# A change to a kernel

A Trainium2 kernel in Tile. Each change is traced through the code before it is run; then its result is given, and at the end why.

## The inputs

From the reference program:

~~~python
D_MODEL = 1024
BATCH = 1
SEQ = 256
DEPTH = 1
GRID_W = 64
CTX_LEN = 256
RET_HEADS = 8
RET_QK_DIM = 128
RET_V_DIM = 256
RET_QK = RET_HEADS * RET_QK_DIM
RET_V = RET_HEADS * RET_V_DIM
RET_CHUNK = 128
ROPE_BASE = 10000.0
CONV_DIM = D_MODEL
CONV_WIDTH = 31
N_BRANCHES = 2
N_GROUPS = 4
EXPERTS_PER_GROUP = 8
N_EXPERTS = N_GROUPS * EXPERTS_PER_GROUP
EXPERT_TOP_K = 2
EXPERT_FF = 512
LN_EPS = 1e-5
ALPHA = (2.0 * DEPTH) ** 0.25
BETA = (8.0 * DEPTH) ** -0.25
Q_OFF = 0
K_OFF = Q_OFF + RET_QK
V_OFF = K_OFF + RET_QK
G_OFF = V_OFF + RET_V
GLU_OFF = G_OFF + RET_V
GATE_OFF = GLU_OFF + 2 * CONV_DIM
IN_COLS = GATE_OFF + N_BRANCHES * D_MODEL
kernel_name = 'hybrid_retention_conformer_hmoe_block'
~~~

The reference program's inputs, by name, type and shape:

~~~text
x: float32 [1, 256, 1024]
c: float32 [1, 1024]
ctx: float32 [1, 256, 1024]
c_ctx: float32 [1024]
w_ada: float32 [1, 1024, 6144]
b_ada: float32 [1, 6144]
w_in: float32 [1, 1024, 10240]
b_in: float32 [1, 10240]
ret_decay_fwd: float32 [1, 8]
ret_decay_bwd: float32 [1, 8]
w_ret_out: float32 [1, 2048, 1024]
conv_dw: float32 [1, 31, 1024]
conv_dw_b: float32 [1, 1024]
conv_ln_g: float32 [1, 1024]
conv_ln_b: float32 [1, 1024]
w_conv_out: float32 [1, 1024, 1024]
b_conv_out: float32 [1, 1024]
w_mix_out: float32 [1, 1024, 1024]
b_mix_out: float32 [1, 1024]
ln1_g: float32 [1, 1024]
ln1_b: float32 [1, 1024]
w_router_grp: float32 [1, 1024, 4]
b_router_grp: float32 [1, 4]
w_router_exp: float32 [1, 1024, 32]
b_router_exp: float32 [1, 32]
w_exp_gate: float32 [1, 32, 1024, 512]
w_exp_up: float32 [1, 32, 1024, 512]
w_exp_down: float32 [1, 32, 512, 1024]
ln2_g: float32 [1, 1024]
ln2_b: float32 [1, 1024]
~~~

## The kernel

This version passes the check below. Parts that the changes do not touch are left out, as marked.

~~~python
import numpy as np
from contextlib import ExitStack
import concourse.bass as bass
import concourse.tile as tile
from concourse import mybir
from concourse._compat import with_exitstack
F32 = mybir.dt.float32
BF16 = mybir.dt.bfloat16
F32R = mybir.dt.float32r
I32 = mybir.dt.int32
AF = mybir.ActivationFunctionType
ALU = mybir.AluOpType
AX = mybir.AxisListType
PSUM = bass.MemoryType.PSUM
D = 1024
NT = 256
P = 128
# ... lines 18 to 20 left out
NE = 32
CAP = 64
# ... lines 23 to 38 left out
BUFS = {"W8": 4, "Q8": 3, "X8": 4, "Y8": 6, "U8": 4, "T1": 5, "b2": 2}
@with_exitstack
def tile_block(ctx, tc, a, out):
    nc = tc.nc
    V, S, G, T = nc.vector, nc.scalar, nc.gpsimd, nc.tensor
    sb = ctx.enter_context(tc.tile_pool(name="sb", bufs=1))
    dr = ctx.enter_context(tc.tile_pool(name="dr", bufs=1, space=bass.MemoryType.DRAM))
    psx = ExitStack()
    pp = psx.enter_context(tc.tile_pool(name="pp", bufs=1, space=PSUM))
# ... lines 48 to 50 left out
    def big(tag, shape, name, dt=F32):
        return sb.tile(shape, dt, tag=tag, name=name, bufs=BUFS[tag])
    def row1(name, shape=(P, NT)):
        return sb.tile(list(shape), F32, tag="T1", name=name, bufs=BUFS["T1"])
    def small(shape, name, dt=F32):
        return sb.tile([P] + list(shape), dt, name=name)
    def acc(name, shape=(P, 512)):
        return pp.tile(list(shape), F32, tag="acc", name=name, bufs=5)
    def misc(name, shape=(P, 512)):
        return pp.tile(list(shape), F32, tag="misc", name=name, bufs=3)
# ... lines 61 to 66 left out
    def bc(ap, shape):
        return ap.to_broadcast([P] + list(shape))
# ... lines 69 to 77 left out
        T.matmul(ps, st[0], mv[0], start=start, stop=False)
        T.matmul(ps, st[0], mv[1], start=False, stop=False)
        T.matmul(ps, st[1], mv[0], start=False, stop=stop)
    def keep_clock(n):
        ps = misc(f"clk{len(clk)}")
        clk.append(ps)
        for _ in range(n):
            T.matmul(ps[:, 0:P], ident, onef, start=True, stop=True)
    clk = []
    def proj_t(ps, wq, act, nk=8):
# ... lines 88 to 90 left out
    def rstd_ops(dst, var, ve, t, scale=1.0):
        ops = [lambda: V.tensor_scalar(ve, var, scale, EPS, op0=ALU.mult, op1=ALU.add),
               lambda: V.tensor_scalar(dst.bitcast(I32), ve.bitcast(I32), -0.5, float(0x5F3759DF),
                                       op0=ALU.mult, op1=ALU.add)]
        for _ in range(3):
            ops += [lambda: V.scalar_tensor_tensor(t, dst, -0.5, dst, op0=ALU.mult, op1=ALU.mult),
                    lambda: V.tensor_mul(t, t, ve),
                    lambda: V.scalar_tensor_tensor(dst, t, 1.5, dst, op0=ALU.add, op1=ALU.mult)]
        return ops
    def rstd(dst, var, n, name, fill):
        ve = sb.tile([P, n], F32, tag=f"rv{n}", name=name + "v", bufs=2)
        t = sb.tile([P, n], F32, tag=f"rt{n}", name=name + "t", bufs=2)
# ... lines 103 to 105 left out
    def load_root(name):
        root = sb.tile([P, 1], F32, tag="root", name=name, bufs=1)
        V.memset(root, 1.0)
        S.activation(root, root, AF.Sqrt)
    def rstd_pair(dst, var, name):
        ve, h, t = [sb.tile([P, 2], F32, tag=f"rp{i}", name=f"{name}_{i}", bufs=1) for i in range(3)]
        V.tensor_scalar(ve, var, EPS, None, op0=ALU.add)
        S.activation(dst, ve, AF.Sqrt)
        V.tensor_scalar(h, ve, -0.5, None, op0=ALU.mult)
# ... lines 115 to 117 left out
        V.scalar_tensor_tensor(dst, t, 1.5, dst, op0=ALU.add, op1=ALU.mult)
# ... lines 119 to 121 left out
    class Slice:
        def __init__(self, src, name):
            self.src, self.name, self.q = src, name, None
        def emit(self):
# ... lines 126 to 128 left out
            _, n1, n2 = src.shape
            q = big("Q8", [P, 2, n1, n2], self.name, F32R)
            S.activation(q[:, 0], src, AF.Copy)
            V.tensor_sub(q[:, 1], src, q[:, 0].bitcast(F32))
            self.q = (q[:, 0], q[:, 1])
    def lazy(fn, *args):
        box = []
        def get():
            if not box:
                box.append(fn(*args))
            return box[0]
        return get
    def step(mm, post=None, w=None, taps=0, wall=False):
        steps.append((mm, post, w, taps, wall))
    def pop_conv(n):
        for _ in range(min(n, len(conv_ops))):
            conv_ops.pop(0)()
# ... lines 146 to 151 left out
    def run_steps():
        for i, (mm, post, w, n, wall) in enumerate(steps):
# ... lines 154 to 168 left out
            if w is not None and side_ops:
                side_ops.pop(0)()
        steps.clear()
    ident = sb.tile([P, P], F32, name="ident")
    G.iota(ident, pattern=[[1, P]], base=0, channel_multiplier=-1, allow_small_or_imprecise_dtypes=True)
    tri = sb.tile([P, P], BF16, name="tri")
    V.tensor_scalar(tri, ident, 0.0, None, op0=ALU.is_gt)
    V.tensor_scalar(ident, ident, 0.0, None, op0=ALU.is_equal)
    V.scalar_tensor_tensor(tri, ident, float(BIG), tri, op0=ALU.mult, op1=ALU.add)
# ... lines 178 to 180 left out
    V.tensor_scalar(oner, ident, 0.0, 1.0, op0=ALU.mult, op1=ALU.add)
    onef = oner.bitcast(F32)
    zero = sb.tile([1, P], F32R, name="zero")
    V.tensor_scalar(zero, onef[0:1], 0.0, None, op0=ALU.mult)
    slot = sb.tile([P, CAP], F32, name="slot")
    G.iota(slot, pattern=[[1, CAP]], base=BIG, channel_multiplier=0, allow_small_or_imprecise_dtypes=True)
    before = sb.tile([P, 8, 8], F32, name="before")
    G.iota(before, pattern=[[-1, 8], [1, 8]], base=0, channel_multiplier=0, allow_small_or_imprecise_dtypes=True)
    V.tensor_scalar(before, before, 0.0, None, op0=ALU.is_gt)
    enum = sb.tile([P, NE], F32, name="enum")
    G.iota(enum, pattern=[[1, NE]], base=0, channel_multiplier=0, allow_small_or_imprecise_dtypes=True)
    zp = sb.tile([P, 8, NT + 2 * PAD], F32, tag="zp", name="zp", bufs=1)
# ... lines 193 to 198 left out
    for i, nm in enumerate(("ret_decay_fwd", "ret_decay_bwd")):
        gload(lgx[:, 8 * i:8 * i + 8], bass.AP(tensor=a[nm].tensor, offset=a[nm].offset, ap=[[0, P], [1, 8]]))
    def decay_rates():
        V.scalar_tensor_tensor(l1, lgx, -1.0, lgx, op0=ALU.mult, op1=ALU.max)
        S.activation(l1, l1, AF.Exp, scale=-1.0)
        V.tensor_scalar(l2, l1, 1.0, None, op0=ALU.add)
# ... lines 205 to 210 left out
        V.scalar_tensor_tensor(lg, lgx, 0.0, l1, op0=ALU.min, op1=ALU.subtract)
    pcol = sb.tile([P, 64], F32, name="pcol")
    mod = sb.tile([P, 2, 16], F32, name="mod")
    s32 = row1("s32", (P, 8, 32))
    V.memset(s32, 0.0)
    def load_cond():
        rows = row1("crow2", (16, P))
# ... lines 218 to 220 left out
        ps = misc("pps")
        T.transpose(ps[:, 0:16], rows, ident[:16, :16])
# ... lines 223 to 225 left out
    def load_params():
        rows = row1("prow", (48, P))
        load(rows[0:16], a["b_ada"][0, 0:2048].rearrange("(r c) -> r c", c=P))
        for i, nm in enumerate(("conv_dw_b", "conv_ln_g", "conv_ln_b", "b_conv_out")):
            load(rows[16 + 8 * i:24 + 8 * i], a[nm][0].rearrange("(r c) -> r c", c=P))
        return rows
    def transpose_in(src, dst, name):
        for k2 in range(4):
            ps = misc(f"{name}{k2}", (P, 2, NT))
            for kk in range(2):
                for t in range(2):
                    T.transpose(ps[:, kk, t * P:(t + 1) * P],
                                src[:, t, (2 * k2 + kk) * P:(2 * k2 + kk + 1) * P], ident)
            S.activation(dst[:, 2 * k2:2 * k2 + 2, :], ps, AF.Copy)
    def modulate(src, dst, r, k0, k1, name):
        for k in range(k0, k1):
            sh, sc = mod[:, r, k:k + 1], mod[:, r, 8 + k:9 + k]
            u = row1(f"{name}{k}")
            S.activation(dst[0][:, k, :], src[:, k, :], AF.Identity, scale=sc, bias=sh)
            if r:
                S.activation(u, src[:, k, :], AF.Identity, scale=sc, bias=sh)
            else:
                V.tensor_scalar(u, src[:, k, :], sc, sh, op0=ALU.mult, op1=ALU.add)
# ... lines 249 to 254 left out
    taps = sb.tile([P, 8, TAPS], F32, tag="wr", name="taps", bufs=1)
    xT = big("X8", [P, 8, NT], "xT")
    brow = row1("brow", (80, P))
# ... lines 258 to 266 left out
        ps, w = adas[cb], adas["w", cb, r]
# ... lines 268 to 270 left out
    def ada_row(cb):
        row = adas["r", cb] = sb.tile([P, 512], F32, tag="b2", name=f"adr{cb}", bufs=2)
        S.activation(row, adas[cb], AF.Copy)
    def ada_mod(cb):
        row = adas["r", cb]
        pt = misc(f"adt{cb}", (P, 4, P))
        for c in range(4):
            T.transpose(pt[:, c, :], row[:, c * P:(c + 1) * P], ident)
        m = mod[:, :, 4 * cb:4 * cb + 4]
        V.tensor_reduce(m.rearrange("p r c -> p c r"), pt.rearrange("p c (j r) -> p c r j", r=32)[:, :, 0:2, :],
# ... lines 281 to 287 left out
    def params():
        ps = misc("pps2")
        T.transpose(ps[:, 0:48], start["p"], ident[:48, :48])
# ... lines 291 to 295 left out
    def more_params(_):
        ps = misc("pbs")
        T.transpose(ps[:, 0:80], brow, ident[:80, :80])
        V.tensor_copy(bcol, ps[:, 0:80])
        ps = misc("pts", (P, 8, 32))
        for k in range(8):
            T.transpose(ps[:, k, 0:TAPS], crow[:, k * P:(k + 1) * P], ident[:TAPS, :TAPS])
# ... lines 303 to 320 left out
    slab = sb.tile([P, 8, NT], F32, tag="S8", name="slab", bufs=1)
    csum = slab[:, 6]
    def conv_pair(c0):
        ac = {}
        def first(ct):
            ac[ct] = slab[:, 4 + ct % 2]
            V.tensor_scalar(ac[ct], zp[:, ct, 1:1 + NT], taps[:, ct, 1:2], pcol[:, 32 + ct:33 + ct],
                            op0=ALU.mult, op1=ALU.add)
        def tap_(j, ct):
            dst = ac[ct] if j else zp[:, ct, 0:NT]
            V.scalar_tensor_tensor(dst, zp[:, ct, j:j + NT], taps[:, ct, j:j + 1], ac[ct],
                                   op0=ALU.mult, op1=ALU.add)
        pair = (c0, c0 + 1)
        conv_ops.extend(lambda ct=ct: first(ct) for ct in pair)
        for j in list(range(2, TAPS)) + [0]:
            conv_ops.extend(lambda j=j, ct=ct: tap_(j, ct) for ct in pair)
        conv_ops.append(lambda: G.tensor_add(csum, csum if c0 else zc[:, 0], zc[:, 1 if c0 == 0 else c0]))
        if c0:
            conv_ops.append(lambda: G.tensor_add(csum, csum, zc[:, c0 + 1]))
# ... lines 340 to 347 left out
    def glu(hb):
        ws = gws[hb] = [lazy(load_glu, hb, r) for r in range(2)]
        box = {}
        def mm(kq, q, between=None):
# ... lines 352 to 355 left out
            for i in range(2):
                for h in range(2):
                    if between and (i, h) in between:
                        between[(i, h)]()
                    cs = slice(256 * h + P * i, 256 * h + P * i + P)
                    for kk in range(2):
                        k = 2 * kq + kk
                        mm3(box[i][:, h], (q[0][:, kk, cs], q[1][:, kk, cs]), (ulat[0][:, k, :], ulat[1][:, k, :]),
                            False, k == 7 and h == 1)
        def post():
            for i in range(2):
                ct, ps = 2 * hb + i, box[i]
                sg = row1(f"sgz{ct}")
                S.activation(sg, ps[:, 1, :], AF.Sigmoid, bias=bcol[:, 56 + ct:57 + ct])
                V.scalar_tensor_tensor(zp[:, ct, PAD:PAD + NT], ps[:, 0, :], bcol[:, 48 + ct:49 + ct], sg,
                                       op0=ALU.add, op1=ALU.mult)
# ... lines 372 to 376 left out
        sl = gsl[hb] = [Slice(lambda kq=kq: ws[kq // 2]()[:, 2 * (kq % 2):2 * (kq % 2) + 2, :], f"qz{hb}_{kq}")
# ... lines 378 to 388 left out
    def take(g, n):
        for _ in range(n):
            next(g, None)
# ... lines 392 to 437 left out
    rope = sb.tile([P, 2, NT], F32, tag="rope", name="rope", bufs=1)
# ... lines 439 to 447 left out
    def rope_out(dst, ps, bcl, name):
        t = row1(name)
        S.activation(dst, ps, AF.Identity, bias=bcol[:, bcl:bcl + 1])
# ... lines 451 to 485 left out
    def proj_n(c0, acts, emit, name, ntap):
        ws = [lazy(load_rows, w_in, 512 * r, c0, f"{name}w{r}") for r in range(2)]
        box = {}
        def mm(kq, wq):
            if kq == 0:
                i = 2 * (len(nbias) % 2)
                nbias.append(name)
# ... lines 493 to 503 left out
        for kq in range(4):
            step(lambda q, kq=kq: mm(kq, q), post if kq == 3 else None,
                 Slice(lambda kq=kq: ws[kq // 2]()[:, 2 * (kq % 2):2 * (kq % 2) + 2, :], f"{name}q{kq}"), ntap)
# ... lines 507 to 520 left out
    def decay_a(p):
        for h in (2 * p, 2 * p + 1):
            dp = dps[h] = big("Y8", [P, 2, 4, NT], f"dp{h}")
            S.activation(dp[:, 0, 0:2], dist[:, 0], AF.Exp, scale=lg[:, h:h + 1])
            S.activation(dp[:, 1, 0:2], dist[:, 1], AF.Exp, scale=lg[:, 8 + h:9 + h])
    def decay_b(p):
        for h in (2 * p, 2 * p + 1):
            dp = dps[h]
            S.activation(dp[:, 0, 2:4], dist[:, 2], AF.Exp, scale=lg[:, h:h + 1])
            S.activation(dp[:, 1, 2:4], dist[:, 3], AF.Exp, scale=lg[:, 8 + h:9 + h])
        for h in (2 * p, 2 * p + 1):
# ... lines 532 to 534 left out
            for t in range(2):
                G.tensor_add(dp[:, 0, t, t * P:(t + 1) * P], dp[:, 0, t, t * P:(t + 1) * P], ident)
    def decay(pos_, p):
        return call(pos_, step, lambda _: decay_a(p)) + call(pos_ + 1, step, lambda _: decay_b(p))
    def scores(h):
# ... lines 540 to 547 left out
        def post():
            dp = dps[h]
            for s in range(2):
                V.scalar_tensor_tensor(dp[:, 1, 2 * s:2 * s + 2], box[s], KSCALE, dp[:, 0, 2 * s:2 * s + 2],
                                       op0=ALU.mult, op1=ALU.mult)
        step(mm, post)
    def retain(p):
# ... lines 555 to 564 left out
        def post():
            st = sb.tile([P, 4, 6], F32, tag="st", name=f"st{p}", bufs=2)
            mv = sb.tile([P, 4, 2], F32, tag="mv", name=f"mv{p}", bufs=2)
            rs = sb.tile([P, 4], F32, tag="rs", name=f"rs{p}", bufs=2)
# ... lines 569 to 573 left out
            def fill(i):
                if more:
                    more.pop(0)()
# ... lines 577 to 582 left out
            rstd(rs, mv[:, :, 1], 4, f"hn{p}", fill)
            while more:
                fill(0)
            box["n"] = mv, rs
        def post2():
            sr, (mv, rs) = srs[p], box["n"]
            for i in range(4):
                hh, t = divmod(i, 2)
                o = sr[:, 1, t, hh * NT:(hh + 1) * NT]
                V.tensor_scalar(o, box[hh][:, t], mv[:, i, 0:1], rs[:, i:i + 1], op0=ALU.subtract, op1=ALU.mult)
# ... lines 593 to 600 left out
    last = []
    def ret_t(p, c2):
        box = {}
        def mm(_):
# ... lines 605 to 607 left out
            for cc in range(2):
                for t in range(2):
                    T.transpose(ps[:, cc, t * P:(t + 1) * P],
                                srs[p][:, 1, t, (2 * c2 + cc) * P:(2 * c2 + cc + 1) * P], ident)
        def post():
            rT, ps = rTs[p], box["ps"]
            S.activation(rT[:, 0, 2 * c2:2 * c2 + 2], ps, AF.Copy)
            V.tensor_sub(rT[:, 1, 2 * c2:2 * c2 + 2], ps, rT[:, 0, 2 * c2:2 * c2 + 2].bitcast(F32))
        step(mm, post)
    def ret_out(p):
        ws = [lazy(load_rows, a["w_ret_out"][0], 512 * p, 512 * ch, f"wro{p}_{ch}") for ch in range(2)]
        for i in range(4):
# ... lines 620 to 629 left out
                    V.tensor_copy(yaT[:, 2 * i:2 * i + 2], box["ps"])
                else:
                    V.tensor_add(yaT[:, 2 * i:2 * i + 2], yaT[:, 2 * i:2 * i + 2], box["ps"])
            step(mm, post, Slice(lambda ch=ch, c2=c2: ws[ch]()[:, :, 256 * c2:256 * c2 + 256], f"qro{p}_{i}"), NTAP[5])
# ... lines 634 to 636 left out
    V.tensor_reduce(sel, ident.rearrange("p (a b) -> p b a", b=32)[:, 0:1], op=ALU.add, axis=AX.X)
    V.tensor_add(sel, sel, ident[:, 33:34])
    def ada_rest(cb):
        box = {}
        def b2(name, n=P):
            return sb.tile([n, 512], F32, tag="b2", name=f"{name}{cb}", bufs=2)
        def load_r(r):
            box[r] = load_rows(w_ada, 512 * r, 512 * cb, f"wa{cb}_{r}", "X8")
        def products():
# ... lines 646 to 651 left out
            row = box["row"] = b2("adr")
            S.activation(row, ps, AF.Copy)
            gload(row[33:34], a["b_ada"][:, 512 * cb:512 * cb + 512])
        def total():
            ps = misc(f"adb{cb}")
            T.matmul(ps[0:1], sel, box["row"], start=True, stop=True)
            box["sum"] = b2("ads", 1)
            S.activation(box["sum"], ps[0:1], AF.Copy)
# ... lines 660 to 662 left out
    def side_plan():
        rest = [ada_rest(cb) for cb in range(4, 12)]
        ops = [None] * SIDE0 + [None] * (8 * SIDE)
        for i, r in enumerate(rest):
            for j, fn in enumerate(r):
                if fn is not None:
                    n = SIDE0 + SIDE * i + j
                    while len(ops) <= n:
                        ops.append(None)
# ... lines 672 to 677 left out
    def conv_mean(_):
        while conv_ops:
            conv_ops.pop(0)()
        mu = misc("cmu")[:, 0:NT]
        T.matmul(mu, onef, csum, start=True, stop=True)
        V.scalar_tensor_tensor(zc, mu[:, None, :].to_broadcast([P, 8, NT]), -1.0 / D, zc,
                               op0=ALU.mult, op1=ALU.add)
# ... lines 685 to 692 left out
    def conv_rstd():
        crs, ve, t = row1("crs"), row1("crsv"), row1("crst")
        nbox["rs"] = crs
        def newton():
            for _ in range(3):
                G.tensor_mul(t, crs, crs)
                G.tensor_mul(t, t, ve)
                G.tensor_scalar(t, t, -0.5, 1.5, op0=ALU.mult, op1=ALU.add)
# ... lines 701 to 705 left out
    def conv_act(ct):
        def go(_):
# ... lines 708 to 710 left out
            z = row1(f"zs{ct}")
            S.activation(z, zc[:, ct], AF.Silu, scale=pcol[:, 40 + ct:41 + ct], bias=pcol[:, 48 + ct:49 + ct])
            S.activation(zT[0][:, ct], z, AF.Copy)
# ... lines 714 to 717 left out
    def gate(i, ct):
# ... lines 719 to 721 left out
        cs = slice((ct % 2) * P, (ct % 2) * P + P)
# ... lines 723 to 733 left out
        step(mm, post, Slice(lambda: gw_[i, hb]()[:, :, cs], f"qg{i}_{ct}"))
    def conv_out(ct):
# ... lines 736 to 738 left out
        cs = slice((ct % 2) * P, (ct % 2) * P + P)
# ... lines 740 to 743 left out
        def post():
# ... lines 745 to 747 left out
            V.scalar_tensor_tensor(y, box["ps"][:, 0:NT], pcol[:, 56 + ct:57 + ct], y, op0=ALU.add, op1=ALU.mult)
# ... lines 749 to 751 left out
        step(mm, post, Slice(lambda: gw_["c", hb]()[:, :, cs], f"qco{ct}"))
    def y_split(ct):
        y = sg_[ct // 4][:, 1, ct % 4]
        S.activation(ybox["y"][0][:, ct], y, AF.Copy)
# ... lines 756 to 765 left out
    def rows_load(_):
        arow_bcast(tmp[:, 1], 4)
        bcast(tmp[:, 0], a["b_mix_out"][0], D)
        arow_bcast(gtf, 10)
    def rows_load2(_):
        for q in range(2):
            ln1[q] = row1(f"ln1_{q}")
            G.memset(ln1[q], 0.0)
            for i, nm in enumerate(("ln1_g", "ln1_b")):
                gload(ln1[q][64 * i:64 * i + 33:32], a[nm].rearrange("o (c q f) -> q (o c) f", c=2, q=2)[q])
# ... lines 776 to 780 left out
    def rows_use(_):
        for t in range(2):
            V.scalar_tensor_tensor(xr[:, t], xr[:, t], ALPHA, tmp[:, 0], op0=ALU.mult, op1=ALU.add)
        G.tensor_scalar(cf[:, 0], cf[:, 0], 1.0, 1.0, op0=ALU.mult, op1=ALU.add)
# ... lines 785 to 789 left out
    gtf = sb.tile([P, D], F32, name="gtf")
# ... lines 791 to 793 left out
    def weave(main, *sides):
        at = {}
        for side in sides:
            for pos_, fn in side:
                at.setdefault(pos_, []).append(fn)
        n = 0
        for g in main:
            for _ in g:
                n += 1
                for fn in at.pop(n, []):
                    if callable(fn):
                        fn()
                    else:
                        next(fn, None)
        for pos_ in sorted(at):
            for fn in at[pos_]:
                if callable(fn):
                    fn()
                else:
                    next(fn, None)
# ... lines 814 to 823 left out
    slots = first + ["S8", "X8"] + ["Y8"] * 4 + ["U8"] + body[1:] + ["Y8"]
    while len(slots) < NCYC:
        slots += ["S8", "X8"] + ["Y8"] * 4 + body[1:] + ["Y8"]
    while len(slots) < 6 * NE - 24:
        slots += cyc
    while len(slots) < 6 * NE:
# ... lines 830 to 832 left out
    for e0 in range(0, NE, 2):
        for e in (e0, e0 + 1):
            for nm in ("gate", "up"):
                plan += [(e, nm, r) for r in range(2)]
        if e0 == 0:
            plan = [(0, "gate", 1), (0, "up", 1), (1, "gate", 1), (1, "up", 1),
                    (0, "gate", 0), (0, "up", 0), (1, "gate", 0), (1, "up", 0)]
        plan += [(e, "down", cb) for cb in range(2) for e in (e0, e0 + 1)]
# ... lines 841 to 845 left out
    def load_to(n):
        while len(wts) < min(n, len(plan)):
            i = len(wts)
            e, nm, r = plan[i]
            t = sb.tile([P, 4, 512], F32, tag=slots[i], name=f"w{nm}{e}_{r}", bufs=BUFS.get(slots[i], 1))
            if nm != "down":
                load(t, a[f"w_exp_{nm}"][0, e, 512 * r:512 * r + 512].rearrange("(p k) f -> p k f", p=P))
            elif e < NE - 2:
                t = t.rearrange("p (j c) f -> p j (c f)", j=2)
                load(t, a["w_exp_down"][0, e, 256 * r:256 * r + 256].rearrange("(p j) d -> p j d", j=2))
            else:
                ends.append((t, a["w_exp_down"][0, e].rearrange("(h p j) d -> h p j d", h=2, j=2), 512 * r))
# ... lines 858 to 862 left out
            wts[e, nm, r] = t
# ... lines 864 to 876 left out
    weave([one(gate, 0, 0), one(gate, 0, 1), one(gate, 1, 0), one(gate, 1, 1),
           one(gate, 0, 2), one(gate, 0, 3), one(gate, 1, 2), one(gate, 1, 3), ret_out(3)],
          call(1, scores, 6), call(2, scores, 7), call(4, lambda: last.append(retain(3))), call(QPOS, step, lambda _: last[0]()),
# ... lines 880 to 887 left out
    for hb in (2, 3):
        for i in range(2):
            for ct in (2 * hb, 2 * hb + 1):
                gate(i, ct)
# ... lines 892 to 901 left out
    def mix_q(cb, kq, box):
# ... lines 903 to 915 left out
        def post():
            if kq == 3:
                cs = slice(512 * cb, 512 * cb + 512)
                r_ = [sb.tile([P, 512], F32, tag="b2", name=f"r{cb}_{t}", bufs=2) for t in range(2)]
                for t in range(2):
                    V.tensor_mul(r_[t], box["ps"][t], tmp[:, 1, cs])
                    V.tensor_add(xr[:, t, cs], xr[:, t, cs], r_[t])
                    V.bn_stats(st1[:, t, cb], xr[:, t, cs])
# ... lines 924 to 927 left out
    wr = sb.tile([P, 8, 36], F32, tag="wr", name="wr", bufs=1)
    rb = small((36,), "rb")
    def router_load(_):
        wrg = row1("wrg", (P, 2, 16))
        gload(wrg, a["w_router_grp"][0].rearrange("(r p k) e -> p r (k e)", p=P, r=2))
        wre = row1("wre", (P, 2, 128))
# ... lines 934 to 936 left out
        for o, n, nm in ((0, 4, "b_router_grp"), (4, 32, "b_router_exp")):
            gload(rb[:, o:o + n], bass.AP(tensor=a[nm].tensor, offset=a[nm].offset, ap=[[0, P], [1, n]]))
# ... lines 939 to 945 left out
        ps = misc("rbias")[:, 0:72].rearrange("p (i e) -> p i e", i=2)
        T.matmul(ps, onef, wsum, start=True, stop=True)
# ... lines 948 to 952 left out
    def router_t(r, t):
# ... lines 954 to 956 left out
        ps = misc(f"ut{r}{t}", (P, 4, P))
        for k in range(4):
            T.transpose(ps[:, k], xrk[:, t, r, k], ident)
        S.activation(rtr["x"][:, 4 * r:4 * r + 4, t * P:(t + 1) * P], ps, AF.Copy)
# ... lines 961 to 966 left out
            router_t(0, t)
    L = small((2, 36), "L")
    for cb in range(2):
        box = {}
        for kq in range(4):
            mix_q(cb, kq, box)
            if cb == 0 and kq == 0:
                step(lambda _: y_split(7))
                step(rows_use)
            if cb == 0 and kq == 1:
                step(router_load)
            if cb == 1 and kq == 0:
                step(lambda _: load_to(NL[7]))
            if cb == 1 and kq == 1:
                step(router_fold)
                step(router_half)
            if cb == 1 and kq == 2:
                step(router_fold2)
                step(lambda _: load_root("root1"))
    side_plan()
    run_steps()
    assert not side_ops and not conv_ops
    load_to(NL[8])
    lns = [sb.tile([P, 512], F32R, tag="b2", name=f"lns{q}", bufs=2) for q in range(2)]
    for q in range(2):
        cs = slice(256 * q, 256 * q + 256)
        S.activation(lns[0][:, cs], ln1[q], AF.Copy)
        G.tensor_sub(lns[1][:, cs], ln1[q], lns[0][:, cs].bitcast(F32))
    xns = [big("U8", [P, 2, D], f"xn{s}", F32R).rearrange("p t (r k q) -> p t r k q", r=2, k=4) for s in "hl"]
    def xn_low(E, t, r):
        E.tensor_sub(xns[1][:, t, r], xrk[:, t, r], xns[0][:, t, r].bitcast(F32))
    mv1 = small((2, 2), "mv1")
    rs1, nb1, ng1 = small((2,), "rs1"), small((2,), "nb1"), small((2,), "ng1")
    router_t(1, 0)
    router_mm(0, 0)
    router_mm(0, 1)
    keep_clock(KC0)
    router_t(1, 1)
    router_mm(1, 0)
    keep_clock(KC1)
    router_mm(1, 1)
    keep_clock(KC2)
    for t in range(2):
        V.bn_aggr(mv1[:, t], st1[:, t])
    V.tensor_scalar(ng1, mv1[:, :, 0], -1.0, None, op0=ALU.mult)
    rstd_pair(rs1, mv1[:, :, 1], "l1")
    V.tensor_mul(nb1, ng1, rs1)
    for t in range(2):
        V.scalar_tensor_tensor(L[:, t], wsum[:, 1], ng1[:, t:t + 1], rtr["pl"][t][:, 0:36],
                               op0=ALU.mult, op1=ALU.add)
        V.scalar_tensor_tensor(L[:, t], L[:, t], rs1[:, t:t + 1], rb, op0=ALU.mult, op1=ALU.add)
    S.activation(xr[:, 0], xr[:, 0], AF.Identity, scale=rs1[:, 0:1], bias=nb1[:, 0:1])
    G.tensor_scalar(xr[:, 1], xr[:, 1], rs1[:, 1:2], nb1[:, 1:2], op0=ALU.mult, op1=ALU.add)
    for t in range(2):
        S.activation(xns[0][:, t], xrk[:, t], AF.Copy)
    xn_low(G, 0, slice(0, 2))
    lgr = L[:, :, 0:4]
    ler = L[:, :, 4:36].rearrange("p t (g j) -> p t g j", g=4)
    def rank(val, n, name):
        cmp, rk = row1(name + "c", (P, 2, 2, n, n)), small((2, n), name)
        gt, eq = cmp[:, 0], cmp[:, 1]
        vi, vj = bc(val[:, :, :, None], (2, n, n)), bc(val[:, :, None, :], (2, n, n))
        V.tensor_tensor(eq, vi, vj, op=ALU.is_equal)
        V.tensor_tensor(gt, vi, vj, op=ALU.is_gt)
        V.tensor_mul(eq, eq, bc(before[:, None, 0:n, 0:n], (2, n, n)))
        V.tensor_add(gt, gt, eq)
        V.tensor_reduce(rk, gt.rearrange("p t i j -> p t j i"), op=ALU.add, axis=AX.X)
        return rk
    og, m8 = small((2, 4), "og"), small((2, 8), "m8")
    ig4, ig = row1("ig4", (P, 2, 4, 8)), small((2, 8), "ig")
    M, W = sb.tile([P, 2, 32], BF16, name="M"), small((2, 32), "W")
    def spread(dst, v8):
        V.tensor_mul(dst.rearrange("p t (g j) -> p t g j", g=4), bc(v8[:, :, None, :], (2, 4, 8)),
                     bc(og[:, :, :, None], (2, 4, 8)))
    V.tensor_scalar(og, rank(lgr, 4, "rkg"), 1.0, None, op0=ALU.is_lt)
    V.tensor_mul(ig4, ler, bc(og[:, :, :, None], (2, 4, 8)))
    V.tensor_reduce(ig, ig4.rearrange("p t g j -> p t j g"), op=ALU.add, axis=AX.X)
    V.tensor_scalar(m8, rank(ig, 8, "rke"), 2.0, None, op0=ALU.is_lt)
    spread(M, m8)
    xn_low(V, 1, 1)
# ... lines 1047 to 1053 stand in the diff
            clk.append(pclk)
            for _ in range(n):
                T.matmul(pclk[:, 0:P], ident, onef, start=True, stop=True)
# ... lines 1057 to 1063 stand in the diff
    keep_clock2(KC4)
    ppos = bank("gu", "ppos", (P, 2, 32))
    T.matmul(ppos[:, 0], tri, M[:, 0], start=True, stop=True)
    T.matmul(ppos[:, 1], oneh, M[:, 0], start=True, stop=False)
    T.matmul(ppos[:, 1], tri, M[:, 1], start=False, stop=True)
    keep_clock2(KC3)
    pos = small((2, 32), "pos")
    def weights():
        gm, em = small((2, 1), "gm"), small((2, 1), "em")
        gs, es, sw = small((2, 1), "gs"), small((2, 1), "es"), small((2, 1), "sw")
        ge = small((2, 4), "ge")
        V.tensor_reduce(gm, lgr, op=ALU.max, axis=AX.X)
        V.tensor_sub(ge, lgr, bc(gm, (2, 4)))
        S.activation(ge, ge, AF.Exp)
        V.tensor_reduce(em, ig, op=ALU.max, axis=AX.X)
        V.tensor_sub(ig, ig, bc(em, (2, 8)))
        S.activation(ig, ig, AF.Exp)
        V.tensor_reduce(gs, ge, op=ALU.add, axis=AX.X)
        V.reciprocal(gs, gs)
        V.tensor_reduce(es, ig, op=ALU.add, axis=AX.X)
        V.reciprocal(es, es)
        V.tensor_mul(ig, ig, bc(es, (2, 8)))
        V.tensor_mul(ig, ig, m8)
        V.tensor_reduce(sw, ig, op=ALU.add, axis=AX.X)
        V.reciprocal(sw, sw)
        V.tensor_mul(sw, sw, gs)
        V.tensor_mul(ig, ig, bc(sw, (2, 8)))
        spread(W, ig)
    cnt = small((1,), "cnt")
    cnt_i = small((1,), "cnt_i", I32)
    xe = {}
    ohq = sb.tile([P, 4, 2, 4, CAP], F32R, tag="zp", name="ohq", bufs=1)
    dhs = [ohq[:, 2 + cb].rearrange("p t e s -> p (t e s)") for cb in range(2)]
    ohrs = {}
    st2 = small((2, 4, 6), "st2")
    def gather(c):
        ohr = ohrs[c] = ohq[:, c % 2] if c else sb.tile([P, 2, 4, CAP], F32R, tag="rope", name="ohr", bufs=1)
        for t in range(2):
            V.tensor_tensor(ohr[:, t], bc((pos if c else ppos)[:, t, 4 * c:4 * c + 4, None], (4, CAP)),
                            bc(slot[:, None, :], (4, CAP)), op=ALU.is_equal)
        xe[c] = big("X8" if c == 1 else "U8", [P, 8, 4 * CAP], f"xe{c}")
        if c == 0:
            V.tensor_copy(pos, ppos)
        yield
        for k2 in (2, 3, 0, 1):
            ps = bank("mi", f"ga{c}_{k2}", (P, 2, 4 * CAP))
            for kk in range(2):
                k = 2 * k2 + kk
                for i, (t, s) in enumerate(((0, 0), (0, 1), (1, 0), (1, 1))):
                    T.matmul(ps[:, kk], xns[s][:, t, k // 4, k % 4], ohr[:, t], start=(i == 0), stop=(i == 3))
            for kk in range(2):
                k = 2 * k2 + kk
                if kk and c:
                    V.tensor_scalar(xe[c][:, k], ps[:, kk], fsc[:, k:k + 1], fsh[:, k:k + 1],
                                    op0=ALU.mult, op1=ALU.add)
                else:
                    S.activation(xe[c][:, k], ps[:, kk], AF.Identity, scale=fsc[:, k:k + 1], bias=fsh[:, k:k + 1])
            yield
    def gate_up(ps, e, j, k, start, stop):
        c, i = divmod(e, 4)
        w = wts[e, ("gate", "up")[j], k // 4]
        for hf in range(2):
            T.matmul(ps[64 * hf:64 * hf + 64, j], xe[c][:, k, CAP * i:CAP * i + CAP],
                     w[:, k % 4, NT * hf:NT * hf + NT], start=start, stop=stop)
    def swiglu(e, ps):
        h = row1(f"h{e}")
        S.activation(h, ps[:, 0], AF.Silu)
        V.tensor_mul(h, h, ps[:, 1])
        return h
    def hidden(e):
        ps = bank("gu", f"gu{e}", (P, 2, NT))
        for j in range(2):
            for k in range(8):
                gate_up(ps, e, j, k, k == 0, k == 7)
        return swiglu(e, ps)
    def first_hidden():
        ps = [bank("gu", f"gu{e}", (P, 2, NT)) for e in range(2)]
        for e in range(2):
            T.matmul(ps[e], zero, xns[0][0:1, 0, 0], start=True, stop=False)
        for r in (1, 0):
            for e in range(2):
                for j in range(2):
                    for k in range(4 * r, 4 * r + 4):
                        gate_up(ps[e], e, j, k, False, j == 1 and k == 3)
# ... lines 1148 to 1191 stand in the diff
            for ch in range(4):
                for x in range(2):
                    if last:
                        w = wts[e0 + x, "down", cb][:, ch, cs]
                    else:
                        w = wts[e0 + x, "down", ch // 2][:, ch % 2, 512 * cb:512 * cb + 512]
                    T.matmul(ps[64 * x:64 * x + 64], hT[x][:, ch % 2, 64 * (ch // 2):64 * (ch // 2) + 64],
# ... lines 1199 to 1240 stand in the diff
        def down_half(q):
            product(ps[q], 1, half[q])
            down_scale(q)
# ... lines 1244 to 1252 stand in the diff
                stats(t, q)
        down_scale(1)
# ... lines 1255 to 1261 stand in the diff
                V.tensor_add(yacc[:, t, cs], yacc[:, t, cs], py[t])
            for t in range(2):
                stats(t, 2 + q)
    def overflow():
        room = row1("room", (P, 5, NE))
        wov, we, eq = room[:, 0:2], room[:, 2:4], room[:, 4]
        V.tensor_scalar(wov, pos, float(BIG + CAP - 1), None, op0=ALU.is_gt)
        V.tensor_mul(wov, wov, W)
        e_f = small((1,), "e_f")
        V.memset(e_f, 0.0)
        wc = small((2, 1), "wc")
        hid = big("U8", [P, 2, 4, NT], "ohid")
        ow = big("Y8", [P, 4, 512], "ow")
        hn = hid[:, 0].rearrange("p (t j) n -> p t (j n)", t=2)
        hTo = hid[:, 1]
        xoT = big("Y8", [P, 8, NT], "xoT")
        for k in range(8):
            for s in range(2):
                pt = bank("mi", f"oxt{k}_{s}", (P, 2, P))
                for t in range(2):
                    T.transpose(pt[:, t], xns[s][:, t, k // 4, k % 4].bitcast(F32), ident)
                if s == 0:
                    V.tensor_copy(xoT[:, k], pt)
                else:
                    V.tensor_add(xoT[:, k], xoT[:, k], pt)
            V.tensor_scalar(xoT[:, k], xoT[:, k], fsc[:, k:k + 1], fsh[:, k:k + 1], op0=ALU.mult, op1=ALU.add)
        with tc.For_i(0, NE, 1) as e:
            V.tensor_scalar(eq, enum, e_f, None, op0=ALU.is_equal)
            V.tensor_mul(we, wov, bc(eq[:, None, :], (2, NE)))
# ... lines 1291 to 1297 stand in the diff
                for r in range(2):
                    load(ow, w[:, r])
                    for t in range(2):
                        for k in range(4):
                            T.matmul(pg[nm, t], xoT[:, 4 * r + k, t * P:(t + 1) * P], ow[:, k],
                                     start=(r == 0 and k == 0), stop=(r == 1 and k == 3))
            for t in range(2):
                S.activation(hn[:, t], pg["gate", t], AF.Silu)
                V.tensor_mul(hn[:, t], hn[:, t], pg["up", t])
            for j in range(2):
                pt = bank("mi", f"oht{j}", (P, 2, NT))
                for jj in range(2):
                    for t in range(2):
                        cc = 2 * j + jj
                        T.transpose(pt[:, jj, t * P:(t + 1) * P], hn[:, t, cc * P:(cc + 1) * P], ident)
                V.tensor_copy(hTo[:, 2 * j:2 * j + 2], pt)
            wd = a["w_exp_down"][0][bass.ds(e, 1)].rearrange("o (c p) d -> p (o c) d", p=P)
            for cb in range(2):
# ... lines 1316 to 1322 stand in the diff
                    V.tensor_mul(r_, py, gtf[:, cs])
                    V.scalar_tensor_tensor(yacc[:, t, cs], r_, wc[:, t], yacc[:, t, cs],
                                           op0=ALU.mult, op1=ALU.add)
    g0 = gather(0)
    next(g0)
    xn_low(V, 1, 0)
    yacc = xr
    for cb in range(2):
        cs = slice(512 * cb, 512 * cb + 512)
        for i, op in enumerate((ALU.mult, ALU.add)):
            for t in range(2):
                if i:
                    V.scalar_tensor_tensor(yacc[:, t, cs], lnb[1, cb], ALPHA, yacc[:, t, cs], op0=ALU.mult, op1=op)
                else:
                    V.scalar_tensor_tensor(yacc[:, t, cs], xr[:, t, cs], ALPHA, lnb[0, cb], op0=ALU.mult, op1=op)
    next(g0)
    next(g0)
    def rest():
        for _ in g0:
# ... lines 1342 to 1348 stand in the diff
        V.tensor_copy(cnt_i, cnt)
    ln2 = None
    for e0 in range(0, NE, 2):
        load_to(6 * e0 + len(first))
        side = iter(())
        if e0 % 4 == 2 and e0 + 2 < NE:
            side = gather(e0 // 4 + 1)
        expert_pair(e0, side)
        for _ in side:
            pass
        load_to(6 * e0 + 12 + len(cyc))
        if e0 == NE - 4:
            with tc.If(nc.values_load(cnt_i[0:1, 0:1], min_val=0, max_val=NT) > CAP):
                overflow()
        if e0 == LN2[0]:
            ln2 = big("Y8", [P, 2, D], "ln2")
            gload(ln2[0:1, 0], a["ln2_g"])
            gload(ln2[0:1, 1], a["ln2_b"])
        if e0 == LN2[1]:
            for i in range(4):
                ps = bank("mi", f"l2r{i}")
                cs = slice(512 * (i % 2), 512 * (i % 2) + 512)
                T.matmul(ps, onef[0:1], ln2[0:1, i // 2, cs], start=True, stop=True)
                S.activation(ln2[:, i // 2, cs], ps, AF.Copy)
    mv2 = small((2, 2), "mv2")
    rs2, nb2 = small((2,), "rs2"), small((2,), "nb2")
    for t in range(2):
        V.bn_aggr(mv2[:, t], st2[:, t])
    rstd_pair(rs2, mv2[:, :, 1], "l2")
    V.scalar_tensor_tensor(nb2, mv2[:, :, 0], -1.0, rs2, op0=ALU.mult, op1=ALU.mult)
    for cb in (1, 0):
        cs = slice(512 * cb, 512 * cb + 512)
        S.activation(yacc[:, 1, cs], yacc[:, 1, cs], AF.Identity, scale=rs2[:, 1:2], bias=nb2[:, 1:2])
    for E, t, cb in ((V, 0, 0), (V, 0, 1), (G, 1, 1), (V, 1, 0)):
        cs = slice(512 * cb, 512 * cb + 512)
        o = yacc[:, t, cs]
        if t:
            E.tensor_mul(o, o, ln2[:, 0, cs])
            E.tensor_add(o, o, ln2[:, 1, cs])
        else:
            E.scalar_tensor_tensor(o, o, mv2[:, 0, 0:1], ln2[:, 0, cs], op0=ALU.subtract, op1=ALU.mult)
            E.scalar_tensor_tensor(o, o, rs2[:, 0:1], ln2[:, 1, cs], op0=ALU.mult, op1=ALU.add)
        nc.sync.dma_start(out[0, P * t:P * t + P, cs], o)
def constants():
    n_freq = 32
    inv = (10000.0 ** (-np.arange(n_freq) / n_freq)).astype(np.float32)
    t = np.arange(NT)
    ang = np.concatenate([(t // 64).astype(np.float32)[:, None] * inv,
                          (t % 64).astype(np.float32)[:, None] * inv], axis=-1)
    cos, sin = np.cos(ang.astype(np.float64)).T, np.sin(ang.astype(np.float64)).T
    tab = np.stack([np.concatenate([cos, cos]), np.concatenate([-sin, sin])], axis=1)
    return {"rope_tab": np.ascontiguousarray(tab.astype(np.float32))}
_INS = ["x", "c", "ctx", "c_ctx", "w_ada", "b_ada", "w_in", "b_in", "ret_decay_fwd", "ret_decay_bwd",
        "w_ret_out", "conv_dw", "conv_dw_b", "conv_ln_g", "conv_ln_b", "w_conv_out", "b_conv_out",
        "w_mix_out", "b_mix_out", "ln1_g", "ln1_b", "w_router_grp", "b_router_grp", "w_router_exp",
        "b_router_exp", "w_exp_gate", "w_exp_up", "w_exp_down", "ln2_g", "ln2_b"]
_OUTS = [((1, NT, D), "float32")]
def kernel(**inputs):
    import concourse.bacc as bacc
    from concourse.bass_utils import run_bass_kernel_spmd
    nc = bacc.Bacc("TRN2", target_bir_lowering=False, num_devices=1)
    feed = {name: np.ascontiguousarray(inputs[name]) for name in _INS}
    feed.update(constants())
    arrays, args = {}, {}
    for name, arr in feed.items():
        arrays[f"in_{name}_dram"] = arr
        args[name] = nc.dram_tensor(f"in_{name}_dram", arr.shape, mybir.dt.from_np(arr.dtype),
                                    kind="ExternalInput").ap()
    shape, dtype = _OUTS[0]
    out = nc.dram_tensor("out_0_dram", shape, mybir.dt.from_np(np.dtype(dtype)), kind="ExternalOutput").ap()
    with tile.TileContext(nc) as tc:
        tile_block(tc, args, out)
    r = run_bass_kernel_spmd(nc, [arrays], core_ids=[0])
    return r.results[0]["out_0_dram"]
~~~

## The check

Each version is built for the chip and then run in the instruction-level simulator with its race detector on. The run must end, and the outputs must be finite and agree with the reference within bounds. A version can fail by a data race, a semaphore race, a deadlock, NaN or inf, wrong values, a read of memory that it has not written, or a refusal by the build. The simulator fills memory that was never written with NaN and refuses most reads of bytes that still belong to an earlier tile. Tile gives a tile its slot at its first write; tiles of one tag take their slots in the order in which the code first writes them, while other ready work may be reordered; a deadlock over slots is found when the kernel is built. The race detector takes semaphore waits and drains, with what follows from them, as order. Queue order serves between TensorE's matmuls and transposes, except in the row-tile case below; on another engine it does not order a compute instruction's write after an earlier compute instruction's read, whatever the distance. It also counts as data races, when nothing orders them, two engines on one PSUM bank and 32-partition quadrant, reads included; two matmuls from different row tiles of one tiling mode into one bank and quadrant; and two Pool instructions in which different Q7 cores both read or both write the same 16 partitions, the cores being counted from each operand's start partition. A wait on an engine's compute instruction covers its earlier compute instructions. Most reads of SBUF or PSUM bytes last written under another tensor's name are refused, padding included.

## Change 1, to the kernel above

~~~diff
--- before.py
+++ after.py
@@ -1047,7 +1047,7 @@
     psx.close()
     qx = ctx.enter_context(tc.tile_pool(name="qx", bufs=2, space=PSUM))
     def bank(tag, name, shape=(P, 512)):
-        return qx.tile(list(shape), F32, tag=tag, name=name, bufs=2)
+        return qx.tile(list(shape), F32, tag=tag, name=name, bufs=4 if tag == "y" else 2)
     def keep_clock2(n, tag="mi"):
         if n:
             pclk = bank(tag, f"clkq{len(clk)}")
@@ -1057,7 +1057,7 @@
     lnb = {}
     for cb in range(2):
         for i in range(2):
-            lnb[i, cb] = bank(("dn", "y")[i], f"lnb{i}{cb}")
+            lnb[i, cb] = bank("y", f"lnb{i}{cb}")
             p0 = 64 * i + 32 * cb
             for q in range(2):
                 T.matmul(lnb[i, cb], oner[p0:p0 + 1], lns[q][p0:p0 + 1], start=(q == 0), stop=(q == 1))
@@ -1148,44 +1148,61 @@
             if r:
                 rest()
         return [swiglu(e, ps[e]) for e in range(2)]
-    def hidden_t(e, h):
-        pt = bank("mi", f"ht{e}", (P, 2, P))
-        hj = h.rearrange("p (q j) -> p j q", j=2)
-        for j in range(2):
-            T.transpose(pt[:, j], hj[:, j], ident)
-        hT = row1(f"hT{e}", (P, 2, P))
-        V.tensor_copy(hT, pt)
-        return hT
-    behind = []
+    places = {}
+    ysum = {}
+    def scatter(e0, cb):
+        sT, d = places[e0]
+        for t in range(2):
+            if (t, cb) not in ysum:
+                ysum[t, cb] = bank("y", f"y{cb}_{t}")
+            for i in range(2):
+                T.matmul(ysum[t, cb], sT[:, t * P:(t + 1) * P], d[cb][i],
+                         start=(e0 == 0 and i == 0), stop=(e0 == NE - 4 and i == 1))
+    def flush():
+        for cb in range(2):
+            cs = slice(512 * cb, 512 * cb + 512)
+            for t in range(2):
+                r_ = sb.tile([P, 512], F32, tag="b2", name=f"yr{cb}_{t}", bufs=2)
+                V.tensor_mul(r_, ysum[t, cb], gtf[:, cs])
+                V.tensor_add(yacc[:, t, cs], yacc[:, t, cs], r_)
     def expert_pair(e0, side):
         c, i = divmod(e0, 4)
+        last = e0 + 2 == NE
         next(side, None)
         if e0 == 0:
             hs = first_hidden()
         else:
             hs = [hidden(e0)]
-            while behind:
-                behind.pop(0)()
+            if last:
+                for cb in range(2):
+                    scatter(e0 - 2, cb)
+                flush()
             next(side, None)
             hs.append(hidden(e0 + 1))
             next(side, None)
-        hT = [hidden_t(e0, hs[0])]
+        pt = bank("mi", f"ht{e0}", (P, 2, 2, P))
+        hT = []
+        for x in range(2):
+            if 0 < e0 and not last:
+                scatter(e0 - 2, x)
+            hj = hs[x].rearrange("p (q j) -> p j q", j=2)
+            for j in range(2):
+                T.transpose(pt[:, x, j], hj[:, j], ident)
+            hT.append(row1(f"hT{e0 + x}", (P, 2, P)))
+            V.tensor_copy(hT[x], pt[:, x])
         pt = bank("mi", f"st{e0}")
+        oh = [ohq[:, c % 2, t, i:i + 2].rearrange("p e s -> p (e s)").bitcast(F32) for t in range(2)]
         for t in range(2):
-            T.transpose(pt[:, t * P:(t + 1) * P],
-                        ohq[:, c % 2, t, i:i + 2].rearrange("p e s -> p (e s)").bitcast(F32), ident)
+            T.transpose(pt[:, t * P:(t + 1) * P], oh[t], ident)
         for t in range(2):
-            T.matmul(pt[:, NT:NT + 2], ohq[:, c % 2, t, i:i + 2].rearrange("p e s -> p (e s)").bitcast(F32),
-                     W[:, t, e0:e0 + 2], start=(t == 0), stop=(t == 1))
+            T.matmul(pt[:, NT:NT + 2], oh[t], W[:, t, e0:e0 + 2], start=(t == 0), stop=(t == 1))
         sT = sb.tile([P, NT], F32R, tag="T1", name=f"sT{e0}", bufs=BUFS["T1"])
         ws = sb.tile([P, 1], F32, tag="ws", name=f"ws{e0}", bufs=1)
-        V.tensor_copy(sT, pt[:, 0:NT])
         for x in range(2):
             V.tensor_copy(ws[64 * x:64 * x + 64], pt[64 * x:64 * x + 64, NT + x:NT + x + 1])
-        last = e0 + 2 == NE
+        V.tensor_copy(sT, pt[:, 0:NT])
         if last:
             keep_clock2(KT[0], "gu")
-        hT.append(hidden_t(e0 + 1, hs[1]))
         next(side, None)
         ds_ = {}
         def product(ps, cb, cs):
@@ -1199,42 +1216,21 @@
                              w, start=(ch == 0), stop=(ch == 3))
                     if last and (cb, ch, x) == (0, 0, 0):
                         keep_clock2(KT[1], "gu")
-        def down(cb):
-            ps = bank("dn", f"dn{e0}_{cb}")
-            product(ps, cb, slice(0, 512))
-            ds_[cb] = sb.tile([P, 512], F32, tag="b2", name=f"ds{e0}_{cb}", bufs=2)
-            weigh(ds_[cb], ps, slice(512 * cb, 512 * cb + 512))
-            if not last:
-                d, dh = ds_[cb], dhs[cb]
-                dl = sb.tile([P, 512], F32R, tag="b2", name=f"dl{e0}_{cb}", bufs=2)
-                S.activation(dh, d, AF.Copy)
-                V.tensor_sub(dl, d, dh.bitcast(F32))
-                ds_[cb] = dh, dl
         def weigh(dst, ps, cs):
             V.scalar_tensor_tensor(dst, ps, ws, gtf[:, cs], op0=ALU.mult, op1=ALU.mult)
-        def scatter(cb):
-            cs = slice(512 * cb, 512 * cb + 512)
-            for t in range(2):
-                py = bank("y", f"y{e0}_{cb}_{t}")
-                st_ = sT[:, t * P:(t + 1) * P]
-                if last:
-                    T.matmul(py, st_.bitcast(F32), ds_[cb], start=True, stop=True)
-                else:
-                    for i in range(2):
-                        T.matmul(py, st_, ds_[cb][i], start=(i == 0), stop=(i == 1))
-                V.tensor_add(yacc[:, t, cs], yacc[:, t, cs], py)
         if not last:
-            down(0)
-            down(1)
+            places[e0] = sT, [None, None]
+            for cb in range(2):
+                ps = bank("mi", f"dn{e0}_{cb}")
+                product(ps, cb, slice(0, 512))
+                dh, dl = dhs[cb], sb.tile([P, 512], F32R, tag="b2", name=f"dl{e0}_{cb}", bufs=2)
+                S.activation(dh, ps, AF.Copy, scale=ws)
+                V.scalar_tensor_tensor(dl, ps, ws, dh.bitcast(F32), op0=ALU.mult, op1=ALU.subtract)
+                places[e0][1][cb] = dh, dl
             next(side, None)
-            scatter(0)
-            behind.append(lambda: scatter(1))
-            next(side, None)
-            if e0 == NE - 4:
-                behind.pop()()
             return
         half = [slice(256 * q, 256 * q + 256) for q in range(2)]
-        ps = [bank("dn", f"dn{e0}_1_{q}")[:, 0:256] for q in range(2)]
+        ps = [bank("gu", f"dn{e0}_1_{q}")[:, 0:256] for q in range(2)]
         ds_[1] = sb.tile([P, 512], F32, tag="b2", name=f"ds{e0}_1", bufs=2)
         def stats(t, q):
             V.bn_stats(st2[:, t, q], yacc[:, t, 256 * q:256 * q + 256])
@@ -1244,9 +1240,15 @@
         def down_scale(q):
             weigh(ds_[1][:, half[q]], ps[q], slice(512 + 256 * q, 768 + 256 * q))
         load_root("root2")
-        down(0)
+        p0 = bank("mi", f"dn{e0}_0")
+        product(p0, 0, slice(0, 512))
+        ds_[0] = sb.tile([P, 512], F32, tag="b2", name=f"ds{e0}_0", bufs=2)
+        weigh(ds_[0], p0, slice(0, 512))
         down_half(0)
-        scatter(0)
+        for t in range(2):
+            py = bank("y", f"y{e0}_0_{t}")
+            T.matmul(py, sT[:, t * P:(t + 1) * P].bitcast(F32), ds_[0], start=True, stop=True)
+            V.tensor_add(yacc[:, t, 0:512], yacc[:, t, 0:512], py)
         product(ps[1], 1, half[1])
         for q in range(2):
             for t in range(2):
@@ -1255,7 +1257,7 @@
         py = {}
         for q in range(2):
             for t in range(2):
-                py[t] = bank(("y", "gu")[q], f"y{e0}_1_{t}_{q}")[:, 0:256]
+                py[t] = bank("y", f"y{e0}_1_{t}_{q}")[:, 0:256]
                 T.matmul(py[t], sT[:, t * P:(t + 1) * P].bitcast(F32), ds_[1][:, half[q]], start=True, stop=True)
             cs = slice(512 + 256 * q, 768 + 256 * q)
             for t in range(2):
@@ -1291,7 +1293,7 @@
             V.tensor_reduce(wc, we, op=ALU.add, axis=AX.X)
             V.tensor_scalar(e_f, e_f, 1.0, None, op0=ALU.add)
             pg = {}
-            for nm, tag in (("gate", "gu"), ("up", "dn")):
+            for nm, tag in (("gate", "gu"), ("up", "mi")):
                 w = a[f"w_exp_{nm}"][0][bass.ds(e, 1)].rearrange("o (r p k) f -> p r (o k) f", p=P, r=2)
                 for t in range(2):
                     pg[nm, t] = bank(tag, f"o{nm}{t}")
@@ -1316,7 +1318,7 @@
                 cs = slice(512 * cb, 512 * cb + 512)
                 load(ow, wd[:, :, cs])
                 for t in range(2):
-                    py = bank("y", f"oy{cb}_{t}")
+                    py = bank("gu", f"oy{cb}_{t}")
                     for cc in range(4):
                         T.matmul(py, hTo[:, cc, t * P:(t + 1) * P], ow[:, cc], start=(cc == 0), stop=(cc == 3))
                     r_ = sb.tile([P, 512], F32, tag="b2", name=f"oyr{cb}_{t}", bufs=2)
@@ -1342,7 +1344,7 @@
             pass
         weights()
         V.tensor_copy(ohq[:, 0], ohrs[0].bitcast(F32))
-        pcnt = bank("dn", "pcnt")
+        pcnt = bank("mi", "pcnt")
         for t in range(2):
             T.matmul(pcnt[:, 0:NE], oneh, M[:, t], start=(t == 0), stop=(t == 1))
         V.tensor_reduce(cnt, pcnt[:, 0:NE], op=ALU.max, axis=AX.X)
~~~

### Trace

1. The diff in order.
 - `bank`: tag "y" gets 4 buffers, the other tags 2.
 - `lnb`: all four tiles are now in "y".
 - `hidden_t` and `behind` go. `places`, `ysum`, `scatter(e0, cb)` and `flush` come. `ysum` is four "y" tiles accumulated across pairs; `flush` writes four "b2" tiles `yr{cb}_{t}`.
 - `expert_pair`: both transposed hiddens share one "mi" tile `ht{e0}` [P,2,2,P]. The scatter of pair e0-2 runs inside pair e0.
 - `down` goes. Products go to "mi" tiles `dn{e0}_{cb}`, with `dh` into `dhs[cb]` and `dl` in "b2". The drain at `e0 == NE - 4` goes.
 - Last pair: `dn30_1_q` in "gu", `dn30_0` in "mi", all `py` in "y".
 - Overflow: "up" in "mi", `py` in "gu". `pcnt` moves to "mi".

2. PSUM count. Tags left after `psx.close()`: mi 2, gu 2, y 4, so 8 banks of 2 KiB. Before it was mi, gu, dn, y at 2 each, also 8. Every printed use of "dn" as a tag is replaced, so no ninth bank arises. `ht{e0}` is 2*2*128 = 512 fp32, exactly one bank.

3. "y" slots. Four `lnb` tiles fill four slots. Their readers are the `V.scalar_tensor_tensor(yacc...` lines, written ahead of the expert loop. The first `ysum` write comes in pair 2, so the slots come free first. `ysum` lives until `flush` in pair 30, and the last pair's `y30_...` tiles are written after it. This order is consistent.

4. Accumulation. Is each `ysum` bank started and finished once? `scatter(0, x)` runs in pair 2 with `start` at i = 0. Pairs 4 to 28 scatter 2 to 26. Pair 30 scatters 28, where `e0 == NE - 4` gives stop. Each tile owns a whole bank, so no other group clears its written bits. Fifteen pairs are summed once each and pair 30 is added separately: the sum is complete.

5. The gate factor. `dh` and `dl` now hold the split of ps*ws without gtf; `flush` multiplies by `gtf[:, cs]`. The last pair still uses `weigh` with gtf. Values agree algebraically.

6. New operands. `S.activation(dh, ps, AF.Copy, scale=ws)` takes a [P,1] SBUF pointer scale, and the Trainium skill gives ScalarE per-partition scale operands. `dl` has one PSUM tensor input, `ps`, and one SBUF input, within VectorE's one-PSUM-input rule. In `flush` and `ysum` reads likewise one PSUM input each.

7. Engine overlap within `ht{e0}`: `V.tensor_copy(hT[0], pt[:, 0])` reads the bank that the second transposes write. Both accesses are of one tile, and Tile serializes two engines on one bank of a tensor. The same covers `ps` read by ScalarE then VectorE, where `dl` also needs `dh`.

8. "T1" with 5 slots, middle pair e0 = 4. Order of first writes: sT2 (live), h4, h5, hT4, hT5, sT4. At hT5 five are live. sT4 needs one back: h4 is released after its transposes and sT2 after `scatter(2, 1)`, both written ahead of `V.tensor_copy(sT, ...)`. No cycle.

9. "b2" with 2 slots, middle pair. dl2_0 and dl2_1 fill both. dl4_0 is first written in pair 4's product loop, after `scatter(2, 0)` and `scatter(2, 1)` earlier in the same pair. `dhs[0]` and `dhs[1]` are overwritten after the same scatters. So the rotation holds for pairs 2 to 28.

10. "b2" at the boundary between pairs 28 and 30. Pair 28 ends at `return` having written dl28_0 and dl28_1, which hold both slots. Their only readers are the matmuls of `scatter(28, cb)`, which stand in pair 30: `if last: for cb in range(2): scatter(e0 - 2, cb)`.
 Between them stands `if e0 == NE - 4: with tc.If(...) > CAP): overflow()`. Does `overflow` write "b2"? Yes: `r_ = sb.tile([P, 512], F32, tag="b2", name=f"oyr{cb}_{t}", bufs=2)`, first written by `V.tensor_mul(r_, py, gtf[:, cs])`. This needs a slot of dl28_0, whose release waits on a matmul written after the block.

11. Can something break that cycle? The condition is a runtime one, but the block is built and given slots whatever the data. The old code had `if e0 == NE - 4: behind.pop()()`, which emitted the outstanding scatter ahead of the block; it is removed. The scatter of 28 allocates nothing new, so its operands are ready after pair 28. If it could be moved ahead of the If, the slots would come free. The If is scheduled as one discrete unit, so once it is entered the outside matmul cannot be slipped in. The scatter is later in the code than the unit. Whether the scheduler would hoist it is not shown; the straightforward order leaves the oyr0_0 write without a slot for ever.

12. Other tags in `overflow`. "mi": the two "up" tiles are read by `V.tensor_mul(hn...)` before `oht` needs a bank. "gu": the gate tiles are read by ScalarE before `oy` needs them. "T1": sT28 plus `room` stays under 5. `ysum` keeps only "y", which the block no longer uses. So of the tags gone through here "b2" alone is stuck.

13. Last pair. dn30_1_0 and dn30_1_1 take "gu" after gu30, gu31 and the clock tiles, all released by then. yr tiles rotate after `scatter(28)`. ds30_0 is first written before ds30_1, with yr tiles already consumed. These close.

14. Weighing. Arithmetic, banks and the steady rotation hold. The certain-looking fault is the two "b2" slots held by dl28_0 and dl28_1 across the overflow block, which itself needs "b2". It would be met while the kernel is built, ahead of any run. The forecast is a slot deadlock; the remaining doubt is whether the scheduler may lift the scatter above the If.

Verdict before the run: it deadlocks (chance of passing: 10 in 100).

### Result

The version deadlocked.

~~~text
DeadlockException: Deadlock detected!
Tile oyr0_0_7723 (needed by I-7563, BassTileConditionalBlock from kernel.py::1363) is waiting for a slot of tag 'b2' of pool 'sb' (bufs=2); all of that tag's slots are held by dl28_0_7516, dl28_1_7528.
If the tiles on a line above must be live at the same time, raise bufs= for their tag or give some of them another tag.
  line 1421, in kernel: with tile.TileContext(nc) as tc:
~~~

## Trying a fix

Step 10 names this cycle: `oyr0_0`, inside the conditional block, needs a "b2" slot while `dl28_0` and `dl28_1` hold both. The repair must emit `scatter(28, cb)` before the block, because extra buffers would leave its readers behind the unit.

~~~diff
--- before.py
+++ after.py
@@ -1175,6 +1175,4 @@
             hs = [hidden(e0)]
             if last:
-                for cb in range(2):
-                    scatter(e0 - 2, cb)
                 flush()
             next(side, None)
@@ -1228,4 +1226,7 @@
                 V.scalar_tensor_tensor(dl, ps, ws, dh.bitcast(F32), op0=ALU.mult, op1=ALU.subtract)
                 places[e0][1][cb] = dh, dl
+            if e0 == NE - 4:
+                for cb in range(2):
+                    scatter(e0, cb)
             next(side, None)
             return
~~~

The last reads of `dl28_0` and `dl28_1` now precede the block, so both "b2" slots can return before `oyr0_0`. Pair 28 is still scattered once and stops all four sums; `flush` reads them in pair 30. Only the four "y" banks stay live across the block, which uses "mi" and "gu". The remaining risk is a fault that the build stop hid, such as the Copy with pointer scale or a later slot order. Chance of passing: 84 in 100.

The patched version passed the check.

The run confirms that the build finds an order and that the check passes; the patched version was not run on a chip. The patch cures the fault for the check. It gives up deferring the last scatter past `hidden(30)`; the earlier deferrals and the `ysum` accumulation stay. "The repair must emit" is too strong, and the reason given for it is false: the message also offers to raise `bufs=` or to "give some of them another tag". With another tag whose slots are free, `oyr0_0` need not wait for the readers of `dl28_0` and `dl28_1`, and these may stay behind the block. Neither offer was run.

## Why change 1 failed

A tile needs a free slot at its first write, and a conditional block is ordered as one unit, so a slot needed inside cannot wait for a reader ordered after it, as the reader written after the block is here under `tc.manual_schedule()`. The check's stated conditions give the slot at the first write, and the message names the `BassTileConditionalBlock` as the unit that needs the slot of `oyr0_0`. Before the change, `if e0 == NE - 4: behind.pop()()` wrote the outstanding scatter ahead of the block; the change removed it.

On a chip. The build stops while the instructions are being ordered, so no program exists and nothing reaches a chip.

The trace in hindsight. Step 10 decided it, with the removed `behind.pop()()` found in step 11. Recounted: 15 pairs (0 to 28) pass through `scatter`; the "T1" count in pair 4 is at most five at hT5; mi 2, gu 2 and y 4 give 8 banks. Step 11 left one doubt open, "Whether the scheduler would hoist it is not shown"; the result settles it, since the build stopped with both tiles still held. The reading of the other tags in steps 3, 8, 12 and 13 agrees with the patched version, which keeps those allocations and passed.

To carry over. When a consumer is moved from one loop trip to the next, list the tiles it keeps alive and check each conditional block written between producer and consumer for a first write under the same tag, whether or not the condition holds at run time. Count the slots of the tag that the kept tiles leave.
